# Rebalancing work between engines in the attention phase, and nesting the expert-block loop into runs of pairs

A Trainium2 kernel in raw Bass, reviewed for correctness before it was run.

## The reference

~~~python
import math
import jax
import jax.numpy as jnp
from jax import lax
import numpy as np
D_MODEL = 1024
BATCH = 1
SEQ = 1024
DEPTH = 1
DEC_BATCH = 8
DEC_SEQ = 1
PAST_LEN = 2048
PAGE_SIZE = 128
MIX_W = D_MODEL
ATTN_W = MIX_W // 2
POOL_W = MIX_W - ATTN_W
HEAD_DIM = 64
N_HEADS = ATTN_W // (2 * HEAD_DIM)
V_DIM = 2 * HEAD_DIM
IN_COLS = 3 * ATTN_W + POOL_W
POOL_WINDOWS = (2, 4, 8, 16)
N_POOL_GROUPS = len(POOL_WINDOWS)
POOL_GW = POOL_W // N_POOL_GROUPS
POOL_BUF = max(POOL_WINDOWS) - 1
ROPE_THETA = 10000.0
Q_BLOCK = 128
N_EXPERTS = 64
TOP_K = 8
N_EXPERT_GROUPS = 8
TOPK_GROUPS = 4
EXPERT_DIM = 256
SHARED_DIM = 256
ROUTED_SCALE = 2.5
MOE_BLOCK = 128
EPS = 1e-6
kernel_name = "hybrid_diffattn_pool_moe_step"
def rmsnorm(x, g):
    xf = x.astype(jnp.float32)
    y = xf * lax.rsqrt(jnp.mean(xf * xf, axis=-1, keepdims=True) + EPS)
    return (y * g.astype(jnp.float32)).astype(x.dtype)
def ada_mod(c, w, b):
    mod = jax.nn.silu(c) @ w + b
    return jnp.split(mod, 6, axis=-1)
def modulate(h, shift, scale):
    return h * (1.0 + scale[:, None, :]) + shift[:, None, :]
def in_proj(h, w_in):
    proj = h @ w_in
    lead = proj.shape[:-1]
    q = proj[..., :ATTN_W].reshape(*lead, N_HEADS, 2, HEAD_DIM)
    k = proj[..., ATTN_W:2 * ATTN_W].reshape(*lead, N_HEADS, 2, HEAD_DIM)
    v = proj[..., 2 * ATTN_W:3 * ATTN_W].reshape(*lead, N_HEADS, V_DIM)
    z = proj[..., 3 * ATTN_W:]
    return q, k, v, z
def rope(x, pos):
    half = HEAD_DIM // 2
    inv_freq = ROPE_THETA ** (-jnp.arange(half, dtype=jnp.float32) / half)
    ang = pos.astype(jnp.float32)[:, None] * inv_freq[None, :]
    cos = jnp.cos(ang)[None, :, None, None, :]
    sin = jnp.sin(ang)[None, :, None, None, :]
    x1 = x[..., :half].astype(jnp.float32)
    x2 = x[..., half:].astype(jnp.float32)
    return jnp.concatenate([x1 * cos - x2 * sin, x2 * cos + x1 * sin], axis=-1).astype(x.dtype)
def diff_lambda(lq1, lk1, lq2, lk2, lam_init):
    return (jnp.exp(jnp.sum(lq1 * lk1).astype(jnp.float32))
            - jnp.exp(jnp.sum(lq2 * lk2).astype(jnp.float32)) + lam_init)
def diff_weights(logits, mask, lam):
    p = jax.nn.softmax(jnp.where(mask, logits, -jnp.inf), axis=-1)
    return p[0] - lam * p[1]
def diff_attn_prompt(q, k, v, lam):
    b, s = q.shape[:2]
    nb = s // Q_BLOCK
    q_blocks = jnp.moveaxis(q.reshape(b, nb, Q_BLOCK, N_HEADS, 2, HEAD_DIM), 1, 0)
    k_pos = jnp.arange(s)
    scale = HEAD_DIM ** -0.5
    def one_block(args):
        qb, i = args
        q_pos = i * Q_BLOCK + jnp.arange(Q_BLOCK)
        causal = k_pos[None, :] <= q_pos[:, None]
        logits = jnp.einsum('bqhmd,bkhmd->mbhqk', qb, k).astype(jnp.float32) * scale
        wts = diff_weights(logits, causal, lam)
        return jnp.einsum('bhqk,bkhe->bqhe', wts.astype(v.dtype), v)
    out = lax.map(one_block, (q_blocks, jnp.arange(nb)))
    return jnp.moveaxis(out, 0, 1).reshape(b, s, N_HEADS, V_DIM)
def diff_attn_sample(q, k, v, lam, k_past, v_past):
    n_new = q.shape[1]
    n_past = k_past.shape[1]
    scale = HEAD_DIM ** -0.5
    l_past = jnp.einsum('bqhmd,bkhmd->mbhqk', q, k_past)
    l_new = jnp.einsum('bqhmd,bkhmd->mbhqk', q, k)
    logits = jnp.concatenate([l_past, l_new], axis=-1).astype(jnp.float32) * scale
    t = jnp.arange(n_new)
    mask = jnp.concatenate([jnp.ones((n_new, n_past), dtype=bool), t[None, :] <= t[:, None]], axis=-1)
    wts = diff_weights(logits, mask, lam).astype(v.dtype)
    return (jnp.einsum('bhqk,bkhe->bqhe', wts[..., :n_past], v_past)
            + jnp.einsum('bhqk,bkhe->bqhe', wts[..., n_past:], v))
def pool_mix(z, pos, w_pool, pool_scale):
    b, L = z.shape[:2]
    zf = z.astype(jnp.float32).reshape(b, L, N_POOL_GROUPS, POOL_GW)
    cs = jnp.cumsum(zf, axis=1)
    outs = []
    for g, w in enumerate(POOL_WINDOWS):
        csg = cs[:, :, g]
        prev = jnp.pad(csg, ((0, 0), (w, 0), (0, 0)))[:, :L]
        cnt = jnp.minimum(pos + 1, w).astype(jnp.float32)[None, :, None]
        outs.append((csg - prev) / cnt - zf[:, :, g])
    d = jnp.stack(outs, axis=2)
    y = jnp.einsum('blgc,gcf->blgf', d, w_pool.astype(jnp.float32)).reshape(b, L, POOL_W)
    return (y * pool_scale.astype(jnp.float32)).astype(z.dtype)
def pool_prompt(z, pos, w_pool, pool_scale):
    return pool_mix(z, pos, w_pool, pool_scale), z[:, -POOL_BUF:]
def pool_sample(z, buf, past_len, w_pool, pool_scale):
    zc = jnp.concatenate([buf.astype(z.dtype), z], axis=1)
    pos = past_len - POOL_BUF + jnp.arange(zc.shape[1])
    return pool_mix(zc, pos, w_pool, pool_scale)[:, POOL_BUF:], zc[:, -POOL_BUF:]
def route(x, w_router, router_bias):
    t = x.shape[0]
    scores = jax.nn.sigmoid((x @ w_router).astype(jnp.float32))
    sel = (scores + router_bias.astype(jnp.float32)).reshape(t, N_EXPERT_GROUPS, -1)
    group_score = jnp.sum(lax.top_k(sel, 2)[0], axis=-1)
    _, gidx = lax.top_k(group_score, TOPK_GROUPS)
    gmask = jnp.zeros((t, N_EXPERT_GROUPS), dtype=bool).at[jnp.arange(t)[:, None], gidx].set(True)
    masked = jnp.where(gmask[:, :, None], sel, -jnp.inf).reshape(t, N_EXPERTS)
    _, idx = lax.top_k(masked, TOP_K)
    w = jnp.take_along_axis(scores, idx, axis=-1)
    w = w / jnp.sum(w, axis=-1, keepdims=True) * ROUTED_SCALE
    return idx, w
def routed_experts(x, idx, wts, w_gate, w_up, w_down):
    t, d = x.shape
    a = t * TOP_K
    flat_e = idx.reshape(a)
    flat_t = jnp.repeat(jnp.arange(t, dtype=jnp.int32), TOP_K)
    flat_w = wts.reshape(a)
    order = jnp.argsort(flat_e)
    e_s, t_s, w_s = flat_e[order], flat_t[order], flat_w[order]
    counts = jnp.bincount(flat_e, length=N_EXPERTS)
    pcounts = (counts + MOE_BLOCK - 1) // MOE_BLOCK * MOE_BLOCK
    start = jnp.cumsum(counts) - counts
    pend = jnp.cumsum(pcounts)
    pstart = pend - pcounts
    dest = pstart[e_s] + jnp.arange(a) - start[e_s]
    n_blocks = -(-a // MOE_BLOCK) + N_EXPERTS
    n_rows = n_blocks * MOE_BLOCK
    tok_p = jnp.full((n_rows,), t, dtype=jnp.int32).at[dest].set(t_s)
    w_p = jnp.zeros((n_rows,), dtype=wts.dtype).at[dest].set(w_s)
    blk_e = jnp.minimum(jnp.searchsorted(pend, jnp.arange(n_blocks) * MOE_BLOCK, side='right'), N_EXPERTS - 1)
    x_pad = jnp.concatenate([x, jnp.zeros((1, d), x.dtype)], axis=0)
    def one_block(args):
        tok_b, w_b, e = args
        xb = x_pad[tok_b]
        hb = jax.nn.silu(xb @ w_gate[e]) * (xb @ w_up[e])
        return (hb @ w_down[e]) * w_b[:, None]
    out = lax.map(one_block, (tok_p.reshape(n_blocks, MOE_BLOCK), w_p.reshape(n_blocks, MOE_BLOCK), blk_e))
    return jax.ops.segment_sum(out.reshape(n_rows, d), tok_p, num_segments=t + 1)[:t]
def moe_ffn(h, lw):
    lead = h.shape[:-1]
    x = h.reshape(-1, h.shape[-1])
    idx, wts = route(x, lw['router_w'], lw['router_bias'])
    routed = routed_experts(x, idx, wts.astype(x.dtype), lw['expert_w_gate'], lw['expert_w_up'], lw['expert_w_down'])
    shared = (jax.nn.silu(x @ lw['shared_w_gate']) * (x @ lw['shared_w_up'])) @ lw['shared_w_down']
    return (routed + shared).reshape(*lead, -1)
def trunk_layer(x, c, pos, lam_init, attend, pool, lw):
    sh1, sc1, g1, sh2, sc2, g2 = ada_mod(c, lw['ada_w'], lw['ada_b'])
    h = modulate(rmsnorm(x, lw['pre_mix_g']), sh1, sc1)
    q, k, v, z = in_proj(h, lw['w_in'])
    q = rope(q, pos)
    k = rope(k, pos)
    lam = diff_lambda(lw['lambda_q1'], lw['lambda_k1'], lw['lambda_q2'], lw['lambda_k2'], lam_init)
    o = attend(q, k, v, lam)
    o = rmsnorm(o, lw['subln_g']) * (1.0 - lam_init)
    pz, pool_state = pool(z)
    m = jnp.concatenate([o.reshape(*o.shape[:2], ATTN_W), pz], axis=-1) @ lw['w_out']
    x = x + g1[:, None, :] * rmsnorm(m, lw['post_mix_g'])
    h2 = modulate(rmsnorm(x, lw['pre_ffn_g']), sh2, sc2)
    f = moe_ffn(h2, lw)
    x = x + g2[:, None, :] * rmsnorm(f, lw['post_ffn_g'])
    k_rows = k.reshape(*k.shape[:3], 2 * HEAD_DIM)
    return x, k_rows, v, pool_state
def setup_inputs(seed: int = 0) -> dict:
    key = jax.random.key(seed)
    ks = jax.random.split(key, 32)
    f32 = jnp.float32
    def nrm(k, shape, s):
        return jax.random.normal(k, shape, f32) * s
    n_pages = PAST_LEN // PAGE_SIZE
    n_used = DEC_BATCH * n_pages
    n_phys = n_used + n_used // 4
    page_table = jax.random.permutation(ks[0], n_phys)[:n_used].reshape(DEC_BATCH, n_pages).astype(jnp.int32)
    kv_shape = (DEPTH, n_phys, PAGE_SIZE, N_HEADS, 2 * HEAD_DIM)
    return {
        'x_prompt': nrm(ks[1], (BATCH, SEQ, D_MODEL), 1.0),
        'x_sample': nrm(ks[2], (DEC_BATCH, DEC_SEQ, D_MODEL), 1.0),
        'c_prompt': nrm(ks[3], (BATCH, D_MODEL), 1.0),
        'c_sample': nrm(ks[4], (DEC_BATCH, D_MODEL), 1.0),
        'cache_k': nrm(ks[5], kv_shape, 1.0),
        'cache_v': nrm(ks[6], kv_shape, 1.0),
        'state_pool': nrm(ks[7], (DEPTH, DEC_BATCH, POOL_BUF, POOL_W), 1.0),
        'page_table': page_table,
        'ada_w': nrm(ks[8], (DEPTH, D_MODEL, 6 * D_MODEL), 0.2 * D_MODEL ** -0.5),
        'ada_b': nrm(ks[9], (DEPTH, 6 * D_MODEL), 0.02),
        'pre_mix_g': 1.0 + nrm(ks[10], (DEPTH, D_MODEL), 0.02),
        'post_mix_g': 1.0 + nrm(ks[11], (DEPTH, D_MODEL), 0.02),
        'pre_ffn_g': 1.0 + nrm(ks[12], (DEPTH, D_MODEL), 0.02),
        'post_ffn_g': 1.0 + nrm(ks[13], (DEPTH, D_MODEL), 0.02),
        'w_in': nrm(ks[14], (DEPTH, D_MODEL, IN_COLS), D_MODEL ** -0.5),
        'w_out': nrm(ks[15], (DEPTH, MIX_W, D_MODEL), MIX_W ** -0.5),
        'lambda_q1': nrm(ks[16], (DEPTH, HEAD_DIM), 0.1),
        'lambda_k1': nrm(ks[17], (DEPTH, HEAD_DIM), 0.1),
        'lambda_q2': nrm(ks[18], (DEPTH, HEAD_DIM), 0.1),
        'lambda_k2': nrm(ks[19], (DEPTH, HEAD_DIM), 0.1),
        'subln_g': 1.0 + nrm(ks[20], (DEPTH, V_DIM), 0.02),
        'pool_w': nrm(ks[21], (DEPTH, N_POOL_GROUPS, POOL_GW, POOL_GW), POOL_GW ** -0.5),
        'pool_scale': 1.0 + nrm(ks[22], (DEPTH, POOL_W), 0.1),
        'router_w': nrm(ks[23], (DEPTH, D_MODEL, N_EXPERTS), D_MODEL ** -0.5),
        'router_bias': nrm(ks[24], (DEPTH, N_EXPERTS), 0.01),
        'expert_w_gate': nrm(ks[25], (DEPTH, N_EXPERTS, D_MODEL, EXPERT_DIM), D_MODEL ** -0.5),
        'expert_w_up': nrm(ks[26], (DEPTH, N_EXPERTS, D_MODEL, EXPERT_DIM), D_MODEL ** -0.5),
        'expert_w_down': nrm(ks[27], (DEPTH, N_EXPERTS, EXPERT_DIM, D_MODEL), EXPERT_DIM ** -0.5),
        'shared_w_gate': nrm(ks[28], (DEPTH, D_MODEL, SHARED_DIM), D_MODEL ** -0.5),
        'shared_w_up': nrm(ks[29], (DEPTH, D_MODEL, SHARED_DIM), D_MODEL ** -0.5),
        'shared_w_down': nrm(ks[30], (DEPTH, SHARED_DIM, D_MODEL), SHARED_DIM ** -0.5),
    }
def reference(x_prompt, x_sample, c_prompt, c_sample, cache_k, cache_v, state_pool, page_table,
              ada_w, ada_b, pre_mix_g, post_mix_g, pre_ffn_g, post_ffn_g, w_in, w_out,
              lambda_q1, lambda_k1, lambda_q2, lambda_k2, subln_g, pool_w, pool_scale,
              router_w, router_bias, expert_w_gate, expert_w_up, expert_w_down,
              shared_w_gate, shared_w_up, shared_w_down):
    seq = x_prompt.shape[1]
    dec_batch, dec_seq = x_sample.shape[:2]
    past_len = page_table.shape[1] * cache_k.shape[2]
    pos_p = jnp.arange(seq)
    pos_s = past_len + jnp.arange(dec_seq)
    y_p, y_s = x_prompt, x_sample
    kp, vp, pp, ksm, vsm, psm = [], [], [], [], [], []
    for l in range(DEPTH):
        lw = {
            'ada_w': ada_w[l], 'ada_b': ada_b[l],
            'pre_mix_g': pre_mix_g[l], 'post_mix_g': post_mix_g[l],
            'pre_ffn_g': pre_ffn_g[l], 'post_ffn_g': post_ffn_g[l],
            'w_in': w_in[l], 'w_out': w_out[l],
            'lambda_q1': lambda_q1[l], 'lambda_k1': lambda_k1[l],
            'lambda_q2': lambda_q2[l], 'lambda_k2': lambda_k2[l],
            'subln_g': subln_g[l],
            'router_w': router_w[l], 'router_bias': router_bias[l],
            'expert_w_gate': expert_w_gate[l], 'expert_w_up': expert_w_up[l],
            'expert_w_down': expert_w_down[l],
            'shared_w_gate': shared_w_gate[l], 'shared_w_up': shared_w_up[l],
            'shared_w_down': shared_w_down[l],
        }
        lam_init = 0.8 - 0.6 * math.exp(-0.3 * l)
        y_p, k_rows, v_rows, buf = trunk_layer(
            y_p, c_prompt, pos_p, lam_init, diff_attn_prompt,
            lambda z: pool_prompt(z, pos_p, pool_w[l], pool_scale[l]), lw)
        kp.append(k_rows)
        vp.append(v_rows)
        pp.append(buf)
        k_past = cache_k[l, page_table].reshape(dec_batch, past_len, N_HEADS, 2, HEAD_DIM)
        v_past = cache_v[l, page_table].reshape(dec_batch, past_len, N_HEADS, V_DIM)
        y_s, k_rows, v_rows, buf = trunk_layer(
            y_s, c_sample, pos_s, lam_init,
            lambda q, k, v, lam: diff_attn_sample(q, k, v, lam, k_past, v_past),
            lambda z: pool_sample(z, state_pool[l], past_len, pool_w[l], pool_scale[l]), lw)
        ksm.append(k_rows)
        vsm.append(v_rows)
        psm.append(buf)
    return (y_p, y_s, jnp.stack(kp), jnp.stack(vp), jnp.stack(pp), jnp.stack(ksm), jnp.stack(vsm), jnp.stack(psm))
_drawn_inputs = setup_inputs
def setup_inputs(seed=0):
    import zlib
    import numpy as np
    out = dict(_drawn_inputs(seed))
    spreads = {}
    factors = {'pre_mix_g': 2.929,
     'post_mix_g': 4.997,
     'pre_ffn_g': 4.352,
     'post_ffn_g': 8.0,
     'lambda_q1': 3.598,
     'lambda_q2': 5.222,
     'lambda_k2': 4.075,
     'subln_g': 8.0,
     'pool_scale': 4.886}
    for name, (base, spread) in spreads.items():
        noise = np.random.default_rng([zlib.crc32(name.encode()), seed]).standard_normal(out[name].shape)
        drawn = base * np.exp(spread * noise) if base else spread * noise
        out[name] = jnp.asarray(drawn.astype(out[name].dtype))
    for name, factor in factors.items():
        out[name] = (out[name] * factor).astype(out[name].dtype)
    return out
~~~

## The kernel before

This version passed the check below.

Parts that the change does not touch are left out, as marked.

~~~python
import math
from contextlib import ExitStack, contextmanager
import numpy as np
import concourse.bass as bass
from concourse import mybir
F32 = mybir.dt.float32
I32 = mybir.dt.int32
U32 = mybir.dt.uint32
ALU = mybir.AluOpType
ACT = mybir.ActivationFunctionType
AX_X = mybir.AxisListType.X
RED = bass.bass_isa.ReduceOp
P = 128
D = 1024
KC = D // P
SEQ = 1024
NT = SEQ // P
NS = 8
PAST = 2048
PAGE = 128
NPG = PAST // PAGE
NH = 4
HD = 64
HM = 2 * NH
AW = NH * 2 * HD
POOL_WINDOWS = (2, 4, 8, 16)
NG = len(POOL_WINDOWS)
BUF = max(POOL_WINDOWS) - 1
IN_COLS = 3 * AW + NG * P
NE = 64
TOPK = 8
EG = 8
TOPG = 4
F = 256
FC = F // P
SCALE_ROUTED = 2.5
EPS = 1e-6
LAM_INIT = 0.8 - 0.6 * math.exp(0.0)
NTOK = SEQ + NS
NBLK = NTOK * TOPK // P + NE
NBLK += NBLK % 2
NEG = -1e30
SLOTS = 4
EARLY = 2
W_SLOT, W_NEW, W_USED = (1, 4), (16, 32), 64
MODS = 6
def constants():
# ... lines 48 to 82 left out
    put("iota_e", np.tile(np.arange(NE), (P, 1)))
    put("lower_g", np.tile((np.arange(EG)[None, :] < np.arange(EG)[:, None]).reshape(1, -1), (P, 1)))
    put("steps_128", np.tile(P * np.arange(1, 9), (P, 1)))
    put("steps_slots", np.tile(SLOTS * np.arange(1, NE // SLOTS + 1), (P, 1)))
    put("block_id", r[:, None])
    put("iota_p", np.tile(r, (P, 1)))
    put("ids", np.stack([np.where(r < NS, SEQ + r - NTOK, 0)] + [t * P + r - NTOK for t in range(NT)], 1))
    put("eps", np.full((P, 1), EPS))
    put("is_sample", (r[:, None] < NS))
    return np.concatenate(parts, 1).astype(np.float32), at
class Step:
    def __init__(self, n, par, turn):
        self.n, self.par, self.turn = n, par, turn
    @property
    def next(self):
        return Step(self.n + 1, 1 - self.par, self.turn + self.par)
    @property
    def last(self):
        return Step(self.n - 1, 1 - self.par, self.turn - 1 + self.par)
def fixed(n):
    return Step(n, n % 2, n // 2)
def wait(eng, sem, value):
    if not isinstance(value, int) or value > 0:
        eng.wait_ge(sem, value)
def addressed(eng, *aps):
    for ap in aps:
        if not isinstance(ap.offset, int):
            eng.lower_val(ap.offset * 4)
    return aps
class Own:
    def __init__(self, eng, sem):
        self.eng, self.sem, self.base, self.n = eng, sem, 0, 0
    def __call__(self, ins):
        ins.then_inc(self.sem, 1)
        self.n += 1
        return ins
    def wait(self):
        self.eng.wait_ge(self.sem, self.base + self.n)
    @contextmanager
    def loop(self, count, per):
        start = self.base + self.n
        with self.eng.Fori(0, count) as i:
            self.base, self.n = i * per + start, 0
            yield i
            assert self.n == per, f"{self.n} steps in the loop, not {per}"
        self.base, self.n = start + count * per, 0
    @contextmanager
    def over_pairs(self, loop, per):
        start = self.base + self.n
        with loop as (it, word):
            self.base, self.n = it * per + start, 0
            yield it, word
            assert self.n == per, f"{self.n} steps in the loop, not {per}"
def build(nc, ins, outs):
    (x_prompt, x_sample, c_prompt, c_sample, cache_k, cache_v, state_pool, page_table, ada_w, ada_b,
# ... lines 138 to 142 left out
    with ctx:
        ctx.enter_context(nc.allow_non_contiguous_dma(reason="small tables"))
        base = nc.sbuf_base + (-nc.sbuf_base) % 64
        def place(name, kb, shape, dt=F32):
            return nc.alloc_sbuf_tensor_at(name, shape, dt, offset=base + int(kb * 1024))
        used = []
        def sem(name, keep=False):
            s = nc.alloc_semaphore(name)
            if not keep:
                used.append(s)
            return s
        def free_semaphores():
            nc.clear_and_free_semaphores(used)
            nc.all_engine_barrier()
            used.clear()
        def dram(name, shape, dt=F32):
            return nc.dram_tensor(name, shape, dt, kind="Internal").ap()
        ps = ctx.enter_context(nc.psum_tensor("ps", [P, 8, 512], F32))
# ... lines 161 to 169 left out
        dec_d = dram("dec_d", (NS, NH, AW))
        rows_d = dram("rows_d", (NBLK * P, D))
        NCONST = const_d.shape[1]
        const = place("const", 0, [P, NCONST])
        tbl = place("tbl", 14.5, [1, 4 * P], I32)
        words = place("words", 16.5625, [1, P // 2], I32)
        neglam = place("neglam", 16.9375, [P, 1])
        subln = place("subln", 16.96875, [P, 1])
        mods = place("mods", 17, [P, MODS, D])
        assert NCONST * 4 <= 14.5 * 1024
        def c(name, rows=P):
            a, b = at[name]
            return const[0:rows, a:b]
        ident = c("ident")
        B1, A1, G1, B2, A2, G2 = range(MODS)
# ... lines 185 to 202 left out
        NCH = MODS * D // 512
# ... lines 204 to 331 left out
        with nc.Block() as block:
            @block.sync
            def _(sp):
# ... lines 335 to 341 left out
                def load_keys(s):
# ... lines 343 to 346 left out
                    for g in range(NPG):
                        page = sp.value_load(tbl[0:1, bass.ds(seq * NPG + g, 1)], min_val=0, max_val=cache_k.shape[1] - 1)
                        keys, = addressed(sp, ck[bass.ds(page, 1)].rearrange("o p d -> p (o d)"))
                        sp.wait_ge(prod_made, NPG * seq + g - 3 + 2 * NPG)
# ... lines 351 to 388 left out
                sp.dma_start(mods[:, 2:, :].rearrange("p m d -> p (m d)"), mod_d[NS, 2 * D:].partition_broadcast(P)
                             ).then_inc(mods_rest_in, 16)
                with sp.Fori(0, 3) as it:
                    for s in (Step(2 * it + 1, 1, it), Step(2 * it + 2, 0, it + 1)):
                        load_x(s.next)
# ... lines 394 to 404 left out
            @block.gpsimd
            def _(pool):
                def products(s):
                    pool.wait_ge(q_in[s.par], 16 * (s.turn + s.par))
                    for g in range(NPG):
                        q = NPG * (s.n - 1) + g
                        pool.wait_ge(k_in[g % 4], (s.n - 1) * 64 + 16 * (g // 4 + 1))
                        wait(pool, prod_read, q - 1)
                        pool.tensor_tensor(prod[g % 2][:, :], kring[g % 4][:, :], qbc[s.par][:, :], ALU.mult
                                           ).then_inc(prod_made, 1)
                pool.sem_inc(prod_made, 2 * NPG)
                products(fixed(1))
                with pool.Fori(0, 3) as it:
                    for s in (Step(2 * it + 2, 0, it + 1), Step(2 * it + 3, 1, it + 1)):
                        products(s)
                products(fixed(8))
            @block.scalar
            def _(act):
# ... lines 423 to 456 left out
                def body(s, last=False):
# ... lines 458 to 462 left out
                    qkT_copy(s)
                with act.Fori(0, 3) as it:
                    for s in (Step(2 * it + 1, 1, it), Step(2 * it + 2, 0, it + 1)):
                        body(s)
# ... lines 467 to 469 left out
            def _(pe):
# ... lines 471 to 527 left out
                def body(s, first, last=False):
# ... lines 529 to 533 left out
                    pool_out(s, P)
                with pe.Fori(0, 3) as it:
                    body(Step(2 * it + 1, 1, it), (it + 3) // 4)
                    body(Step(2 * it + 2, 0, it + 1), 1)
# ... lines 538 to 618 left out
        wtsT = [place(f"wtsT{j}", 97 + 4 * j, [P, NT, P]) for j in range(2)]
        qz = [place(f"qz{m}", 105 + 4 * m, [P, SEQ]) for m in range(2)]
        o_h = place("o_h", 113, [P, NT, P])
        mixh = place("mixh", 117, [P, NT, P])
# ... lines 623 to 638 left out
        w_out_here = sem("w_out_here", keep=True)
        qz_in, qz_free, zeroed = sem("qz_in"), sem("qz_free"), sem("zeroed")
        vn_in = [sem(f"vn_in{j}") for j in range(2)]
        v_in = [sem(f"v_in{j}") for j in range(8)]
# ... lines 643 to 647 left out
            sem("w_made"), sem("wt_tr"), sem("wt_here"), sem("pv_done"), sem("o_here"), sem("o_sq"))
        ms2, rt2, o_scaled, oT_tr, mixh_here, mixh_out = (
            sem("ms2"), sem("rt2"), sem("o_scaled"), sem("oT_tr"), sem("mixh_here"), sem("mixh_out"))
        dmax, gmax, sc_sub, sc_exp, dsum, gsum, wv_made, dve2 = (
            sem("dmax"), sem("gmax"), sem("sc_sub"), sem("sc_exp"), sem("dsum"), sem("gsum"), sem("wv_made"), sem("dve2"))
        od_in, od_ms, od_rt, od_made, odT_tr, mixs_here, mixs_out = (
            sem("od_in"), sem("od_ms"), sem("od_rt"), sem("od_made"), sem("odT_tr"), sem("mixs_here"), sem("mixs_out"))
        CR_EXP, CR_W, CR_WTT, CR_WT, CR_PV, CR_O, CR_DEC, CR_DECM, CR_MIX, CR_QZ, CR_V = 1, 2, 2, 1, 2, 1, 1, 2, 1, 1, 8
        with nc.Block() as block:
            @block.sync
            def _(sp):
                sp.wait_ge(zeroed, 2)
                with sp.Fori(0, NH) as hd:
                    top, low = addressed(sp, qT_d[bass.ds(hd, 1), 0:HD, :].rearrange("o p t -> p (o t)"),
                                         qT_d[bass.ds(hd, 1), HD:P, :].rearrange("o p t -> p (o t)"))
                    sp.wait_ge(qz_free, hd + CR_QZ)
                    sp.dma_start(qz[0][0:HD, :], top).then_inc(qz_in, 16)
                    sp.dma_start(qz[1][HD:P, :], low).then_inc(qz_in, 16)
                    for j in range(2):
                        row, = addressed(sp, v_samp_d[bass.ds(2 * hd + j, 1), :])
                        sp.wait_ge(dec_mm, 2 * hd + j - 1 + CR_DECM)
                        sp.dma_start(vnew[j][:, :], row).then_inc(vn_in[j], 16)
                    for q in range(2 * NPG):
                        page = sp.value_load(tbl[0:1, bass.ds(hd * (2 * NPG) + q, 1)], min_val=0, max_val=cache_v.shape[1] - 1)
                        vals, = addressed(sp, cv[bass.ds(page, 1)].rearrange("o p d -> p (o d)"))
                        sp.wait_ge(v_used, hd * (2 * NPG) + q - 7 + CR_V)
                        sp.dma_start(vring[q % 8][:, :], vals).then_inc(v_in[q % 8], 16)
                sp.dma_start(w_out_sb[:, :, :], w_out[0].rearrange("(c p) n -> p c n", p=P)).then_inc(w_out_here, 16)
                sp.dma_start(v_prompt[0, 0].rearrange("(n p) h d -> p n (h d)", p=P), v_all[:, :, :]).then_inc(v_out, 16)
                for j in range(2):
                    sp.wait_ge(dec_out[j], 16 * NH + 16)
                for seq in range(NS):
                    sp.dma_start(od[seq * NH:(seq + 1) * NH, 0, :],
                                 dec_d[seq].rearrange("h (g d) -> (h g) d", g=NH)[0:NH * NH:NH + 1, :]).then_inc(od_in, 16)
                sp.wait_ge(mixs_here, 1)
                sp.dma_start(mix_d[0, :, 0:NH, 0:NS], mixs[:, :, :]).then_inc(mixs_out, 16)
                sp.wait_ge(mixs_out, 16)
                sp.wait_ge(v_out, 16)
            @block.gpsimd
            def _(pool):
                pool.wait_ge(dmax, 1)
                pool.partition_all_reduce(dm[:, 1, :], dm[:, 0, :], P, RED.max).then_inc(gmax, 1)
                pool.wait_ge(dsum, 1)
                pool.partition_all_reduce(dm[:, 3, :], dm[:, 2, :], P, RED.add).then_inc(gsum, 1)
            @block.scalar
            def _(act):
                act.sem_inc(exp_done[0], CR_EXP)
                act.sem_inc(exp_done[1], CR_EXP)
                act.sem_inc(wt_here, CR_WT)
                act.sem_inc(dec_here, CR_DEC)
                for j in range(2):
                    act.sem_inc(dec_out[j], 16)
                act.sem_inc(mixh_here, CR_MIX)
                act.sem_inc(mixh_out, 16)
                act.wait_ge(sc_sub, 1)
                scf = sc.rearrange("p s g c -> p (s g c)")
                act.activation(scf, scf, ACT.Exp).then_inc(sc_exp, 1)
                def decoded(hd, j):
                    seq = 2 * hd + j
                    act.wait_ge(dec_mm, seq + 1 + CR_DECM)
                    act.wait_ge(dec_out[j], 16 * hd + 16)
                    act.activation(dec[j][:, :], ps[0:NH, 7, :], ACT.Copy).then_inc(dec_here, 1)
                    act.wait_ge(dec_here, seq + 1 + CR_DEC)
                    act.dma_start(dec_d[bass.ds(seq, 1)].rearrange("o h d -> (o h) d"), dec[j][:, :]).then_inc(dec_out[j], 16)
                with act.Fori(0, NH) as hd:
                    def turned(i):
                        s = hd * NT + i
                        act.wait_ge(wt_tr, s + 1 + CR_WTT)
                        act.wait_ge(pv_done, s - 1 + CR_PV)
                        act.activation(wtsT[i % 2][:, 0:i + 1, :], ps[:, 4:6, :].rearrange("p b (k t) -> p (b k) t", t=P)[:, 0:i + 1],
                                       ACT.Copy).then_inc(wt_here, 1)
                    def square(i):
                        act.wait_ge(o_here, hd * NT + i + 1 + CR_O)
                        if i:
                            act.wait_ge(o_sq, hd * NT + i)
                        act.activation(junk[:, :], o_h[:, i, :], ACT.Square, accum_out=so[:, i:i + 1]).then_inc(o_sq, 1)
                    for i in range(NT):
                        s = hd * NT + i
                        if i == NT // 2:
                            decoded(hd, 0)
                        for m in range(2):
                            act.wait_ge(nmax_here[m], s + 1)
                            act.wait_ge(w_made, s - 1 + CR_W)
                            act.activation(exps[i % 2][m][:, 0:(i + 1) * P],
                                           ps[:, 2 * m:2 * m + 2, :].rearrange("p b t -> p (b t)")[:, 0:(i + 1) * P], ACT.Exp,
                                           bias=s2[i % 2][:, m:m + 1], accum_out=s2[i % 2][:, 2 + m:3 + m]).then_inc(exp_done[m], 1)
                        if i >= 1:
                            turned(i - 1)
                        if i >= 2:
                            square(i - 2)
                    turned(NT - 1)
                    square(NT - 2)
                    square(NT - 1)
                    act.wait_ge(ms2, hd + 1)
                    act.activation(so[:, 16:24], so[:, 8:16], ACT.Sqrt).then_inc(rt2, 1)
                    decoded(hd, 1)
                    mix_to, = addressed(act, mix_d[1:NT + 1, :, bass.ds(hd, 1), :].rearrange("n p o t -> p n (o t)"))
                    act.wait_ge(oT_tr, hd + 1)
                    act.wait_ge(mixh_out, 16 * hd + 16)
                    act.activation(mixh[:, :, :], ps[:, 4:6, :].rearrange("p b (k t) -> p (b k) t", t=P), ACT.Copy,
                                   scale=subln[:, 0:1]).then_inc(mixh_here, 1)
                    act.wait_ge(mixh_here, hd + 1 + CR_MIX)
                    act.dma_start(mix_to, mixh[:, :, :]).then_inc(mixh_out, 16)
                act.wait_ge(od_ms, 1)
                act.activation(sd[:, 2:3], sd[:, 1:2], ACT.Sqrt).then_inc(od_rt, 1)
                act.wait_ge(mixh_out, 16 * NH + 16)
            @block.tensor
            def _(pe):
                pe.sem_inc(wt_tr, CR_WTT)
                pe.sem_inc(pv_done, CR_PV)
                pe.sem_inc(dec_mm, CR_DECM)
                pe.sem_inc(qz_free, CR_QZ)
                pe.sem_inc(v_used, CR_V)
                pe.wait_ge(zeroed, 2)
                with pe.Fori(0, NH) as hd:
                    def scores(i):
                        s = hd * NT + i
                        if i == 0:
                            pe.wait_ge(qz_in, 32 * hd + 32)
                        for m in range(2):
                            pe.wait_ge(exp_done[m], s + CR_EXP)
                            for b in range(i // 4 + 1):
                                n = min(512, (i + 1) * P - 512 * b)
                                last = pe.matmul(ps[:, 2 * m + b, 0:n], qz[m][:, i * P:(i + 1) * P],
                                                 kT[:, bass.ds(hd, 1), 512 * b:512 * b + n].rearrange("p o t -> p (o t)"),
                                                 start=True, stop=True)
                            c0 = (i % 4) * P
                            last = pe.matmul(ps[:, 2 * m + i // 4, c0:c0 + P], ident, c("causal"), start=False, stop=True,
                                             skip_group_check=True)
                            last.then_inc(s_done[m], 1)
                        if i == NT - 1:
                            pe.wait_ge(s_done[1], hd * NT + NT)
                            pe.sem_inc(qz_free, 1)
                    def values(i):
                        for j in range(4):
                            q = 4 * i + j
# ... lines 784 to 793 left out
                            if g == NPG - 1:
                                pe.matmul(ps[0:NH, 7, :], wVh[0:1, q // NPG, NPG, :], vnew[q // NPG][:, :],
                                          start=False, stop=True).then_inc(dec_mm, 1)
                    def turn(i):
                        s = hd * NT + i
                        pe.wait_ge(w_made, s + 1 + CR_W)
                        pe.wait_ge(wt_here, s + CR_WT)
                        if i == 0:
                            pe.wait_ge(mixh_here, hd + CR_MIX)
                        for j in range(i + 1):
                            last = pe.transpose(ps[:, 4 + j // 4, (j % 4) * P:(j % 4 + 1) * P], wts[i % 2][:, j * P:(j + 1) * P], ident)
                        last.then_inc(wt_tr, 1)
                    def product(i):
                        s = hd * NT + i
                        pe.wait_ge(wt_here, s + 1 + CR_WT)
                        pe.wait_ge(o_here, s + CR_O)
                        for j in range(i + 1):
                            last = pe.matmul(ps[:, 6, 0:P], wtsT[i % 2][:, j, :], v_all[:, j, bass.ds(hd * P, P)],
                                             start=(j == 0), stop=(j == i))
                        last.then_inc(pv_done, 1)
                    for i in range(NT):
                        scores(i)
                        values(i)
                        if i >= 1:
                            turn(i - 1)
                            product(i - 1)
                    turn(NT - 1)
                    product(NT - 1)
                    pe.wait_ge(o_scaled, hd + 1)
                    for i in range(NT):
                        last = pe.transpose(ps[:, 4 + i // 4, (i % 4) * P:(i % 4 + 1) * P], o_h[:, i, :], ident)
                    last.then_inc(oT_tr, 1)
                pe.wait_ge(od_made, 1)
                pe.transpose(ps[:, 1, 0:NS * NH], od[:, 1, :], c("ident", NS * NH)[:, 0:NS * NH]).then_inc(odT_tr, 1)
            @block.vector
            def _(dve):
                own = Own(dve, dve2)
                dve.sem_inc(w_made, CR_W)
                dve.sem_inc(o_here, CR_O)
                dve.memset(qz[0][:, :], 0.0).then_inc(zeroed, 1)
                dve.memset(qz[1][:, :], 0.0).then_inc(zeroed, 1)
                dmv = dm.rearrange("p a (s c) -> p a s c", s=NS)
                by_page = sc.rearrange("p s g c -> p s c g")
                dve.tensor_reduce(dmv[:, 0], by_page, AX_X, ALU.max).then_inc(dmax, 1)
                dve.wait_ge(gmax, 1)
                dve.tensor_tensor(sc[:, :, :, :], sc[:, :, :, :], dmv[:, 1].unsqueeze(2).to_broadcast([P, NS, NPG + 1, HM]),
                                  ALU.subtract).then_inc(sc_sub, 1)
                dve.wait_ge(sc_exp, 1)
                dve.tensor_reduce(dmv[:, 2], by_page, AX_X, ALU.add).then_inc(dsum, 1)
                dve.wait_ge(gsum, 1)
                own(dve.reciprocal(dm[:, 0, :], dm[:, 3, :]))
                own.wait()
                r = dm[:, 0, :].rearrange("p (s h m) -> p s h m", s=NS, m=2)
                own(dve.tensor_scalar(r[:, :, :, 1], r[:, :, :, 1], neglam[:, 0:1], None, ALU.mult))
                own.wait()
                e = sc.rearrange("p s g (h m) -> p s g h m", m=2)
                own(dve.tensor_tensor(wV[:, :, :, :], e[:, :, :, :, 0],
                                      r[:, :, :, 0].unsqueeze(2).to_broadcast([P, NS, NPG + 1, NH]), ALU.mult))
                own(dve.tensor_tensor(wtmp[:, :, :, :], e[:, :, :, :, 1],
                                      r[:, :, :, 1].unsqueeze(2).to_broadcast([P, NS, NPG + 1, NH]), ALU.mult))
                own.wait()
                dve.tensor_tensor(wV[:, :, :, :], wV[:, :, :, :], wtmp[:, :, :, :], ALU.add).then_inc(wv_made, 1)
                dve.wait_ge(wv_made, 1)
                with own.loop(NH, 8 * 3 + 1) as hd:
                    dve.wait_ge(dec_mm, 2 * hd + CR_DECM)
                    dve.tensor_copy(wVh[:, :, :, :], wV[:, bass.ds(2 * hd, 2), :, :]).then_inc(wvh_made, 1)
                    def maxima(i):
                        s = hd * NT + i
                        for m in range(2):
                            dve.wait_ge(s_done[m], s + 1)
                            dve.tensor_reduce(s2[i % 2][:, m:m + 1],
                                              ps[:, 2 * m:2 * m + 2, :].rearrange("p b t -> p (b t)")[:, 0:(i + 1) * P], AX_X,
                                              ALU.max, negate=True).then_inc(nmax_here[m], 1)
                    def combine(i):
                        s = hd * NT + i
                        st_, k = s2[i % 2], (i + 1) * P
                        for m in range(2):
                            dve.wait_ge(exp_done[m], s + 1 + CR_EXP)
                        own(dve.reciprocal(st_[:, 4:6], st_[:, 2:4]))
                        own.wait()
                        own(dve.tensor_scalar(st_[:, 6:7], st_[:, 5:6], neglam[:, 0:1], None, ALU.mult))
# ... lines 875 to 954 left out
        OH = 4
        oh_p = [place(f"oh_p{j}", 160 + 4 * j, [P, TOPK, P]) for j in range(OH)]
        oh_b = [place(f"oh_b{j}", 176 + 4 * j, [P, TOPK, P]) for j in range(OH)]
        tok_f = place("tok_f", 130.25, [P, NBLK + 2])
        zrow = place("zrow", 205, [2, D // 2])
        route_w = place("route_w", 203, [P, T9, TOPK])
        dst_i = place("dst_i", 203.5, [P, T9 * TOPK], I32)
        tokb = place("tokb", 204, [P, NBLK + 2], I32)
        w_dn = place("w_dn", 41, [P, SLOTS, FC * D])
        w_gu = place("w_gu", 73, [P, SLOTS, 2, KC * F])
# ... lines 965 to 980 left out
        def tokens(s):
            return (SEQ, NS) if isinstance(s.n, int) and s.n == 0 else ((s.n - 1) * P, P)
        with nc.Block() as block:
            @block.sync
            def _(sp):
# ... lines 986 to 1013 left out
                stores(fixed(0))
                with sp.Fori(0, 3) as it:
                    for s in (Step(2 * it + 1, 1, it), Step(2 * it + 2, 0, it + 1)):
                        loads(s.next)
# ... lines 1018 to 1036 left out
            def _(act):
# ... lines 1038 to 1057 left out
                body(fixed(0), NS)
                with act.Fori(0, NT // 2) as it:
                    for s in (Step(2 * it + 1, 1, it), Step(2 * it + 2, 0, it + 1)):
                        body(s, P)
# ... lines 1062 to 1068 left out
            def _(pe):
# ... lines 1070 to 1093 left out
                route(fixed(0), NS)
                with pe.Fori(0, 3) as it:
                    for s in (Step(2 * it + 1, 1, it), Step(2 * it + 2, 0, it + 1)):
                        out(s.next, P)
# ... lines 1098 to 1114 left out
                for t in range(T9):
                    pe.wait_ge(oh_p_made, t + 1)
                    pe.wait_ge(oh_b_ids, t + 1)
                    for k in range(TOPK):
                        last = pe.matmul(ps[:, 5, 0:NBLK], oh_p[t % OH][:, k, :], oh_b[t % OH][:, k, 0:NBLK],
                                         start=(t == 0 and k == 0), stop=(t == T9 - 1 and k == TOPK - 1))
                    last.then_inc(tok_mm, 1)
            @block.vector
            def _(dve):
# ... lines 1124 to 1246 left out
                do(dve.scalar_tensor_tensor(out=bt[:, 2:3], in0=bt[:, 0:1], scalar=EARLY - 0.5, in1=bt[:, 2:3],
                                            op0=ALU.is_gt, op1=ALU.mult))
                do(dve.tensor_scalar(sel[:, 2, 0:NE // SLOTS], c("steps_slots"), bt[:, 0:1], None, ALU.is_le))
                do(dve.tensor_reduce(bt[:, 5:6], sel[:, 2, 0:NE // SLOTS], AX_X, ALU.add))
                do(dve.tensor_copy(bt[:, 6:7], ps[:, 4, NE:NE + 1]))
                own(dve.scalar_tensor_tensor(out=bt[:, 3:4], in0=bt[:, 6:7], scalar=c("block_id"), in1=bt[:, 6:7],
                                             op0=ALU.is_gt, op1=ALU.mult))
                do(dve.scalar_tensor_tensor(out=bt[:, 1:2], in0=bt[:, 5:6], scalar=-float(SLOTS), in1=bt[:, 0:1],
                                            op0=ALU.mult, op1=ALU.add))
                dve.tensor_copy(bt_i[:, :], bt[:, 0:4]).then_inc(bt_made, 1)
                do(dve.memset(tok_f[:, NBLK:NBLK + 2], 0.0))
                dve.wait_ge(tok_mm, T9)
                do(dve.tensor_copy(tok_f[:, 0:NBLK], ps[:, 5, 0:NBLK]))
                do(dve.tensor_scalar(tokb[:, :], tok_f[:, :], float(NTOK), None, ALU.add))
                dve.wait_ge(bt_in, 16)
                pair = tbl[0:1, :].rearrange("o (q r) -> o q r", r=8)
                do(dve.tensor_scalar(words[:, :], pair[:, :, 3], 0.0, float(W_USED), ALU.is_gt, ALU.mult))
                for place_in_word, col in ((W_SLOT[0], 1), (W_SLOT[1], 5), (W_NEW[0], 2), (W_NEW[1], 6)):
                    do(dve.scalar_tensor_tensor(out=words[:, :], in0=pair[:, :, col], scalar=float(place_in_word),
                                                in1=words[:, :], op0=ALU.mult, op1=ALU.add))
        free_semaphores()
        xg = [place(f"xg{j}", 137 + 4 * j, [P, D]) for j in range(2)]
        xT = [place(f"xT{j}", 145 + 4 * j, [P, KC, P]) for j in range(2)]
        sg = [place(f"sg{j}", 153 + j, [P, F]) for j in range(2)]
        hb = [place(f"hb{j}", 155 + j, [P, F]) for j in range(2)]
        hT = [place(f"hT{j}", 157 + j, [P, FC, P]) for j in range(2)]
        yb = [place(f"yb{j}", 159 + 4 * j, [P, D]) for j in range(2)]
        idx = [place(f"idx{j}", 167 + j / 16, [P, 1], I32) for j in range(2)]
        zrows = place("zrows", 168, [P, 2 * D])
        s_gu = place("s_gu", 176, [P, 2, KC * F])
        s_dn = place("s_dn", 192, [P, FC, D])
        sw_in = sem("sw_in", keep=True)
        zrows_made, z_rows_out = sem("zrows_made"), sem("z_rows_out")
        we_in = [sem(f"we_in{j}") for j in range(2)]
        xg_in = [sem(f"xg_in{j}") for j in range(2)]
        rows_out = [sem(f"rows_out{j}") for j in range(2)]
        x_tr, xT_here, gu_mm, sg_here, hb_made, h_tr, hbT_here, dn_mm, y_here, idx_here = (
            sem("x_tr"), sem("xT_here"), sem("gu_mm"), sem("sg_here"), sem("hb_made"), sem("h_tr"), sem("hbT_here"),
            sem("dn_mm"), sem("y_here"), sem("idx_here"))
        dve4, pool4, ended4 = sem("dve4"), sem("pool4"), sem("ended4")
        WE = 48
        CR_DN = SLOTS
        CR = 2
        @contextmanager
        def pairs_of_blocks(eng):
            with eng.Fori(0, NBLK // 2) as it:
                word = eng.value_load(words[0:1, bass.ds(it, 1)], min_val=0, max_val=2 * W_USED - 1)
                with eng.If(word // W_USED):
                    yield it, word
        def slot_of(word, j):
            return (word // W_SLOT[j]) % SLOTS
        def pairs_done(eng):
            return (eng.value_load(tbl[0:1, 3:4], min_val=NE, max_val=NBLK) + 1) // 2
        with nc.Block() as block:
            @block.sync
            def _(sp):
                sp.sem_inc(dn_mm, CR_DN)
                for j in range(2):
                    sp.sem_inc(we_in[j], WE)
                blocks = sp.value_load(tbl[0:1, 3:4], min_val=NE, max_val=NBLK)
                sp.wait_ge(zrows_made, 1)
                with pairs_of_blocks(sp) as (it, word):
                    for j in range(2):
                        b = 2 * it + j
                        e = sp.value_load(tbl[0:1, bass.ds(b * 4, 1)], min_val=0, max_val=NE - 1)
                        slot, new = slot_of(word, j), (word // W_NEW[j]) % 2
                        computed = sp.lower_val(b + 1)
                        sp.wait_ge(we_in[j], WE * (it + 1))
                        sp.wait_ge(dn_mm, computed)
                        for n, w in enumerate((ew_gate, ew_up)):
                            sp.dma_start(w_gu[:, bass.ds(slot, 1), n, :].rearrange("p o f -> p (o f)"),
                                         w[0][bass.ds(e, 1)].rearrange("o (p k) f -> p (o k f)", k=KC),
                                         cond=new).then_inc(we_in[j], 16)
                        sp.dma_start(w_dn[:, bass.ds(slot, 1), :].rearrange("p o f -> p (o f)"),
                                     ew_down[0][bass.ds(e, 1)].rearrange("o (p c) n -> p (o c n)", c=FC),
                                     cond=new).then_inc(we_in[j], 16)
                    far = NBLK // 2 - 1 - it
                    sp.dma_start(rows_d[bass.ds(far * (2 * P), 2 * P), :].rearrange("(p r) d -> p (r d)", p=P), zrows[:, :],
                                 cond=(far * 2 - blocks + NBLK) // NBLK).then_inc(z_rows_out, 16)
                for n, w in enumerate((sw_gate, sw_up)):
                    sp.dma_start(s_gu[:, n, :], w[0].rearrange("(p k) f -> p (k f)", k=KC)).then_inc(sw_in, 16)
                sp.dma_start(s_dn[:, :, :], sw_down[0].rearrange("(p c) n -> p c n", c=FC)).then_inc(sw_in, 16)
                pairs = pairs_done(sp)
                done, filled = sp.lower_val(WE * (pairs + 1)), sp.lower_val(16 * pairs)
                for j in range(2):
                    sp.wait_ge(we_in[j], done)
                sp.wait_ge(z_rows_out, filled)
                sp.sem_inc(ended4, 1)
            @block.gpsimd
            def _(pool):
                own = Own(pool, pool4)
                pool.sem_inc(x_tr, CR)
                def gather(b, j):
                    pool.wait_ge(x_tr, b + 1)
                    own(pool.tensor_copy(idx[j][:, :], tokb[:, bass.ds(b, 1)]))
                    own.wait()
                    pool.sem_inc(idx_here, 1)
                    pool.indirect_dma_start(out=xg[j][:, :], out_offset=None, in_=h2_d[:, :],
                                            in_offset=bass.IndirectOffsetOnAxis(ap=idx[j][:, 0:1], axis=0)
                                            ).then_inc(xg_in[j], 16)
                for j in range(2):
                    gather(j, j)
                with own.over_pairs(pairs_of_blocks(pool), 2) as (it, _):
                    for j in range(2):
                        gather(2 * it + 2 + j, j)
# ... lines 1352 to 1375 left out
            def _(pe):
# ... lines 1377 to 1408 left out
                for b in range(2):
                    turn(b, 0, b)
                with pairs_of_blocks(pe) as (it, word):
                    slots = [slot_of(word, j) for j in range(2)]
                    for j in range(2):
                        gate_up(2 * it + j, it, j, slots[j])
# ... lines 1415 to 1473 left out
        dn5_read, dve5, pool5 = sem("dn5_read"), sem("dve5"), sem("pool5")
        def load_h2(eng, s):
            _, rows = tokens(s)
            eng.dma_start(hx[s.par][:, :, 0:rows], h2T_d[bass.ds(s.n, 1)].rearrange("o p (k t) -> p (o k) t", k=KC)[:, :, 0:rows]
                          ).then_inc(hx_in[s.par], 16)
        with nc.Block() as block:
            @block.sync
            def _(sp):
# ... lines 1482 to 1500 left out
                load_x1(fixed(2))
                with sp.Fori(0, 3) as it:
                    for s in (Step(2 * it + 1, 1, it), Step(2 * it + 2, 0, it + 1)):
                        stores(s)
# ... lines 1505 to 1509 left out
            @block.gpsimd
            def _(pool):
                own = Own(pool, pool5)
                def gather(s, rows):
                    wait(pool, summed, s.n - 1)
                    own(pool.tensor_copy(didx[s.par][:, :], dst_i[:, bass.ds(s.n * TOPK, TOPK)]))
                    own.wait()
                    pool.sem_inc(didx_here, 1)
                    for k in range(TOPK):
                        pool.indirect_dma_start(out=rk[s.par][0:rows, k, :], out_offset=None, in_=rows_d[:, :],
                                                in_offset=bass.IndirectOffsetOnAxis(ap=didx[s.par][0:rows, k:k + 1], axis=0)
                                                ).then_inc(rk_in[s.par], 16)
# ... lines 1522 to 1528 left out
            def _(act):
# ... lines 1530 to 1546 left out
                norm(fixed(0), NS)
                with act.Fori(0, 2) as it:
                    for s in (Step(2 * it + 1, 1, it), Step(2 * it + 2, 0, it + 1)):
                        gated(s.next.next, P)
# ... lines 1551 to 1557 left out
            def _(pe):
# ... lines 1559 to 1578 left out
                body(fixed(0), NS)
                with pe.Fori(0, NT // 2) as it:
                    for s in (Step(2 * it + 1, 1, it), Step(2 * it + 2, 0, it + 1)):
                        body(s, P)
# ... lines 1583 to 1639 left out
_INS = ["x_prompt", "x_sample", "c_prompt", "c_sample", "cache_k", "cache_v", "state_pool", "page_table", "ada_w",
# ... lines 1641 to 1643 left out
_OUTS = [(1, SEQ, D), (NS, 1, D), (1, 1, SEQ, NH, 2 * HD), (1, 1, SEQ, NH, 2 * HD), (1, 1, BUF, NG * P),
         (1, NS, 1, NH, 2 * HD), (1, NS, 1, NH, 2 * HD), (1, NS, BUF, NG * P)]
def kernel(**inputs):
# ... lines 1647 to 1652 left out
    for name, a in given.items():
        arrays[f"in_{name}"] = a
        args.append(nc.dram_tensor(f"in_{name}", a.shape, mybir.dt.from_np(a.dtype), kind="ExternalInput").ap())
    outs = [nc.dram_tensor(f"out_{i}", shape, F32, kind="ExternalOutput").ap() for i, shape in enumerate(_OUTS)]
    build(nc, args, outs)
    r = run_bass_kernel_spmd(nc, [arrays], core_ids=[0])
    return tuple(r.results[0][f"out_{i}"] for i in range(len(_OUTS)))
~~~

## The change

The change shortens idle stretches in two phases. In the attention phase GpSimd zeroes one of the two padded query buffers while VectorE zeroes the other, and ScalarE evacuates the second decode sequence of each head before it finishes the prompt tail. In the expert phase the 64 block pairs are visited as eight runs of eight. A run whose first pair is unused is skipped whole, so the unused tail costs fewer loop trips on every engine.

~~~diff
--- before.py
+++ after.py
@@ -684,8 +684,9 @@
                 sp.wait_ge(mixs_out, 16)
                 sp.wait_ge(v_out, 16)
             @block.gpsimd
             def _(pool):
+                pool.memset(qz[1][:, :], 0.0).then_inc(zeroed, 1)
                 pool.wait_ge(dmax, 1)
                 pool.partition_all_reduce(dm[:, 1, :], dm[:, 0, :], P, RED.max).then_inc(gmax, 1)
                 pool.wait_ge(dsum, 1)
                 pool.partition_all_reduce(dm[:, 3, :], dm[:, 2, :], P, RED.add).then_inc(gsum, 1)
@@ -734,14 +735,14 @@
                         if i >= 1:
                             turned(i - 1)
                         if i >= 2:
                             square(i - 2)
+                    decoded(hd, 1)
                     turned(NT - 1)
                     square(NT - 2)
                     square(NT - 1)
                     act.wait_ge(ms2, hd + 1)
                     act.activation(so[:, 16:24], so[:, 8:16], ACT.Sqrt).then_inc(rt2, 1)
-                    decoded(hd, 1)
                     mix_to, = addressed(act, mix_d[1:NT + 1, :, bass.ds(hd, 1), :].rearrange("n p o t -> p n (o t)"))
                     act.wait_ge(oT_tr, hd + 1)
                     act.wait_ge(mixh_out, 16 * hd + 16)
                     act.activation(mixh[:, :, :], ps[:, 4:6, :].rearrange("p b (k t) -> p (b k) t", t=P), ACT.Copy,
@@ -830,9 +831,8 @@
                 own = Own(dve, dve2)
                 dve.sem_inc(w_made, CR_W)
                 dve.sem_inc(o_here, CR_O)
                 dve.memset(qz[0][:, :], 0.0).then_inc(zeroed, 1)
-                dve.memset(qz[1][:, :], 0.0).then_inc(zeroed, 1)
                 dmv = dm.rearrange("p a (s c) -> p a s c", s=NS)
                 by_page = sc.rearrange("p s g c -> p s c g")
                 dve.tensor_reduce(dmv[:, 0], by_page, AX_X, ALU.max).then_inc(dmax, 1)
                 dve.wait_ge(gmax, 1)
@@ -1283,17 +1283,24 @@
         x_tr, xT_here, gu_mm, sg_here, hb_made, h_tr, hbT_here, dn_mm, y_here, idx_here = (
             sem("x_tr"), sem("xT_here"), sem("gu_mm"), sem("sg_here"), sem("hb_made"), sem("h_tr"), sem("hbT_here"),
             sem("dn_mm"), sem("y_here"), sem("idx_here"))
         dve4, pool4, ended4 = sem("dve4"), sem("pool4"), sem("ended4")
+        RUN = 8
+        assert NBLK // 2 % RUN == 0
         WE = 48
         CR_DN = SLOTS
         CR = 2
         @contextmanager
         def pairs_of_blocks(eng):
-            with eng.Fori(0, NBLK // 2) as it:
-                word = eng.value_load(words[0:1, bass.ds(it, 1)], min_val=0, max_val=2 * W_USED - 1)
-                with eng.If(word // W_USED):
-                    yield it, word
+            def word_of(it):
+                return eng.value_load(words[0:1, bass.ds(it, 1)], min_val=0, max_val=2 * W_USED - 1)
+            with eng.Fori(0, NBLK // 2 // RUN) as run:
+                with eng.If(word_of(run * RUN) // W_USED):
+                    with eng.Fori(0, RUN) as i:
+                        it = run * RUN + i
+                        word = word_of(it)
+                        with eng.If(word // W_USED):
+                            yield it, word
         def slot_of(word, j):
             return (word // W_SLOT[j]) % SLOTS
         def pairs_done(eng):
             return (eng.value_load(tbl[0:1, 3:4], min_val=NE, max_val=NBLK) + 1) // 2
~~~

## The check

The check is the build for the chip, then a run in the instruction-level simulator with its race detector on. The run must end, and the outputs must be finite and agree with the reference within bounds. The ways it can end:

A. it passes
B. a data race: two accesses to the same memory (SBUF, PSUM or DRAM) that nothing orders, a PSUM bank conflict among them
C. a semaphore race: a wait that different increments can meet, or an increment or clear that is not ordered with a wait and can change what the wait sees
D. deadlock or hang: instructions wait on each other for ever, whether the build finds the cycle, the simulator stops, or the run times out
E. NaN or inf turns up in an output or on the way
F. wrong values: finite, but they differ from the reference by more than the check allows
G. a read of memory that was never written or still holds another tile's data, or an access out of bounds
H. the build refuses the kernel: no space, an operand or instruction that the hardware rules do not allow, or a check of the builder such as low-precision accumulation
I. the chip stops the program with an error

## The review, before the run

**Expert loop, the largest change.** `NTOK` is 1032, so `NBLK` = 8256 // 128 + 64 = 128. There are 64 pairs, `RUN` = 8 divides them, and `it = run * RUN + i` covers 0..63 once, in the old order.

Skipping a run is valid only if used pairs form a prefix. The used bit comes from `pair[:, :, 3]`, which is column 3 of block 2q. That column is set by `is_gt` of the block total against `block_id`, so it is monotone in q. An unused first pair therefore means an unused rest, and a partly used run still tests each pair through the inner `If`.

All engines read the same `words`, written in the previous phase, so they take the same trips.

Counts after the loop are unchanged:
- `pairs_done` still equals the number of bodies executed.
- `WE * (pairs + 1)` matches 48 initial plus 48 per pair on each `we_in[j]`.
- `16 * pairs` matches `z_rows_out`.

`own.over_pairs` uses `it * per + start`, which remains the linear trip number.

Indices stay in range:
- `words` reaches 63 of 64.
- `tokb` reaches 2·63+2+1 = 129 of 130.
- `far` runs from 63 down to 0.

Zero fill needs at least 32 used pairs. `min_val=NE` gives 64 blocks, so that holds as before.

What remains is the builder: a loop inside an `If` inside a loop, one more counter and one more loaded word, and offsets made from two registers. The old code already lowered a two-register expression in `(far * 2 - blocks + NBLK) // NBLK`, and an `If` inside a loop. Register pressure rises by about three values per engine. This cannot be closed from the visible lines, but nothing points to a refusal.

**`decoded(hd, 1)` moved ahead of `turned(NT - 1)`.** It waits for `dec_mm` of sequence 2hd+1. That increment is in `values(7)` at q = 31.
- PE runs `scores(7)`, `values(7)`, `turn(6)`, `product(6)`, `turn(7)`.
- ScalarE has already passed `turned(6)`, which waits for `turn(6)`, so `values(7)` has been issued before it and needs nothing later from ScalarE.
- `scores(7)` needs the exponentials of tile 6, and `product(5)` needs `turned(5)`. Both precede the new place. There is no cycle.
- SP's `vnew[1]` load waits for `dec_mm >= 2*hd + 2`, which only needs sequences of earlier heads.

Bank 7 is read after the final accumulating matmul. `dec_here` still increments once per sequence in the same order, so the reuse wait on PE, which is not shown but passed before, sees the same values. `dec[1]` is guarded by `dec_out[1] >= 16*hd + 16`, and its DMA follows the `dec_here` wait.

The old position also made ScalarE wait on itself after the `Sqrt`. The next `Sqrt` remains ordered without that, through `rt2`, the scaling, `o_scaled` and `oT_tr`. `junk` across heads is ordered by `ms2`.

**`qz[1]` zeroed by GpSimd.** `zeroed` now gets one increment from each of two engines. Both consumers wait for 2, the total, so no partial arrival can satisfy them. SP's load into `qz[1][HD:P, :]` and PE's reads both come after that wait. The memset is in SBUF, fp32, and does not touch `dm`, so the later all-reduces are unaffected. It precedes the `dmax` wait and blocks on nothing. Reuse of that address from the earlier phase rests on the phase boundary, as it did for VectorE, which reads `sc` there with no wait.

**Numerics.** No arithmetic or accumulation order changes.

**Least trusted place:** the nested `pairs_of_blocks`, for how the builder lowers the two-counter expressions and allocates registers.

Chances: A 0.86, B 0.03, C 0.02, D 0.02, E 0.005, F 0.015, G 0.01, H 0.035, I 0.005.

Forecast: A.

## The result

The version passed the check.

## Which parts matter

Each of these was run through the same check:

- the change without its part at lines 688 to 688 (from `pool.wait_ge(dmax, 1)`) of the kernel before: deadlocked ("DeadlockException: Deadlock detected! / simulate(): machine quiescent with 7 timeline(s) still parked — deadlock: /   core 0 I-3209: parked on SemWait { wait: SyncWait { sync_type: semaphore, id: 172, ant_name: Some("zeroed"), wait_mode: sem_ge_imm, wait_value: Some(2), wait_reg: None }, receive_overhead_ns: 0 }")
- the change without its part at lines 738 to 738 (from `turned(NT - 1)`) of the kernel before: deadlocked ("DeadlockException: Deadlock detected! / simulate(): machine quiescent with 7 timeline(s) still parked — deadlock: /   core 0 I-3434: parked on SemWait { wait: SyncWait { sync_type: semaphore, id: 183, ant_name: Some("v_used"), wait_mode: sem_ge_reg, wait_value: None, wait_reg: Some("SP_tmp_3431") }, receive_overhead_ns: 0 }")
- the change without its part at lines 834 to 834 (from `dve.memset(qz[1][:, :], 0.0).then_inc(zeroed, 1)`) of the kernel before: failed with a data race ("RaceCondition: Single-core race (core 0) / WRITE(qz1_3177) without proper synchronization with prior op WRITE(qz1_3177) which is Pool instruction #134, but this WRITE is only synchronized with Pool instructions through #133. / Prior Instruction I-3938 :  PL Memset out=[dt.float32@qz1_3177_set:[[1024, 128], [1, 1024]]] mode=Const constant=0  update:S[zeroed]++1")

## Why

Three of the altered places have a run with a part left out. The expert loop has none, so its explanation rests on reading the code.

**`zeroed`: one increment for each buffer.** VectorE keeps `dve.memset(qz[0][:, :], 0.0).then_inc(zeroed, 1)`. GpSimd adds `pool.memset(qz[1][:, :], 0.0).then_inc(zeroed, 1)`. SP and PE each wait for 2 before their loops, which is the full total, so passing it proves that both buffers are zero. Only then does SP load `qz[1][HD:P, :]`.

- Without GpSimd's memset, the total is 1. The wait stands first in SP's program and, after PE's credits, ahead of PE's loop, and no printed line supplies a second increment. The run deadlocked on `zeroed` with `wait_value: Some(2)`. The message does not say whether the printed instruction is SP's or PE's.
- With VectorE's old memset kept as well, the total is 3 against a wait for 2. VectorE's two increments can open the wait while GpSimd is still writing, and the two memsets write the same buffer with nothing between them. The detector reported `WRITE(qz1_3177)` against GpSimd's memset. It does not name the second writer, which could be VectorE's memset or SP's load.

**`decoded(hd, 1)` once per head, early enough and late enough.** In PE's order, `values(7)` comes before `turn(6)`. At q = 4·7 + 3 = 31 it finishes sequence 2hd+1 and increments `dec_mm`. ScalarE reaches the new place after `turned(6)`, which has waited for `turn(6)`. The matmuls it needs were therefore issued earlier and need nothing from later in ScalarE's program.

Calling it at the start of i = 6 would close a cycle (not run). PE's `scores(7)` stands before `values(7)` and waits for the exponentials of tile 6. ScalarE would issue those only after the call, which waits for `values(7)`.

The run without the inserted line has no call for odd sequences at all, because the old call is gone too. ScalarE's call for sequence 2 waits for `dec_here` to reach 2 + 1 + 1 = 4. The credit, sequence 0 and sequence 2 itself give 3, so that wait could never be met. The run deadlocked, and the printed waiter is on `v_used`. SP loads pages of `vring` ahead of PE, and PE's releases presumably come in `values`, in lines left out. The PE lines that would link the missing `dec_here` to the missing release are left out, so that middle step is inferred.

**The expert loop.** `NBLK` is 128, which gives 64 pairs in eight runs of eight. `it = run * RUN + i` takes each of 0..63 once and in order. Every wait built on `it` keeps its old value, `sp.wait_ge(we_in[j], WE * (it + 1))` and the base in `over_pairs` among them.

Skipping a run by its first pair is right because the used bit comes from `pair[:, :, 3]`. That column is positive only while the block total exceeds `block_id`, so used pairs form a prefix. The inner `If` still handles a run that is used in part. All engines read the same `words`, so they run the same bodies.

Yielding `i` in place of `it` would restart the counts and indices in each run. Testing a run by its last pair would drop the used pairs of a run used in part and leave the final `we_in` wait short. Neither was run.

**Not settled.** The loop nest was not run apart from the other edits. The number of used pairs in the checked input is not shown, so neither is whether a run ended part-way. No time is shown for either version.

## On a chip

The pass does not show whether the change saves time, since no timing is shown and the skipped loop trips are an expected gain read from the code. The Trainium skill's page "GPSIMD Engine Reference" says that a Pool instruction completes only when all eight cores have finished. By that page, waiting for both `zeroed` increments covers GpSimd's whole memset on a chip too.

## The review in hindsight

The forecast was right. Two steps decided it. The first was the count on `zeroed`: "Both consumers wait for 2, the total, so no partial arrival can satisfy them". The runs support it from one side, with a hang when the total is 1. The second was placing `values(7)` before `turn(6)` in PE's order, which ruled out a cycle through the moved `decoded(hd, 1)`.

The prefix argument for used pairs was worked out from `is_gt` and `block_id`. No run isolates it, but the pass agrees with it. The doubt about registers and two-counter expressions was stated as open, and the build accepted them.

One argument is right but leaves a step unsaid: "Reuse of that address from the earlier phase rests on the phase boundary, as it did for VectorE". The write moved to another engine, so what held for VectorE does not by itself hold for GpSimd. The firmer ground is a phase boundary that covers every engine, GpSimd included. No `free_semaphores` call stands at that phase boundary. The conclusion was still right.

## What to carry to other kernels

When a write moves to another engine, recount its semaphore: where increments from several engines can arrive in any order and the wait has to prove all of the writes done, its value must equal the total of the increments that can have arrived by then. In the runs above, one increment too few hung, and keeping the old write beside the new one raced. When a call moves within an engine's program, check that it still occurs exactly once per trip, and find its producer's place in the other engine's order. Dropping the call showed up as a wait on a different semaphore, `v_used`, so the first parked wait in a deadlock message need not name the missing step.
